# Transformer block with modulated inputs, dense and top-k sparse attention, MLP

A Trainium2 kernel in Tile, and a series of changes to it. Each change is traced through the code, then its result is given.

The kernel normalises and modulates 1024 tokens, then holds the transposed activations as high and low `F32R` halves in the 32 slots of `hpool`, so that `mm3` forms each product from three matmuls. Eight stick-breaking heads run as four pairs after the index scores, while the bitwise top-k search, the `dq` projections and the modulation chunks are interleaved with them through fixed lists such as `TK` and `DQ`. Eight sparse softmax heads follow, then the output projection, and a second set of pools holds the MLP. Scores sit in two-bank PSUM tiles placed by `zwin`, and outputs of the heads, but for the last sparse pair, pass through DRAM tiles. Dependencies between tiles order the engines, and each tag's `bufs` slots limit how far work runs ahead.

## The inputs

The reference program's inputs, by name, type and shape:

~~~text
x: float32 [1, 1024, 1024]
c: float32 [1, 1024]
w_mod: float32 [1, 1024, 6144]
b_mod: float32 [1, 6144]
g_attn: float32 [1, 1024]
w_in: float32 [1, 1024, 3272]
kv_norm_g: float32 [1, 128]
w_uv: float32 [1, 8, 128, 64]
g_out_a: float32 [1, 512]
g_out_b: float32 [1, 512]
w_out: float32 [1, 1024, 1024]
g_mlp: float32 [1, 1024]
w_up: float32 [1, 1024, 4096]
w_down: float32 [1, 4096, 1024]
rel_bias: float32 [32, 8]
g_final: float32 [1024]
~~~

## The kernel

This version passes the check below.

~~~python
from contextlib import ExitStack
import concourse.bass as bass
import concourse.tile as tile
from concourse import mybir
from concourse.masks import make_identity
from concourse._compat import with_exitstack
F32 = mybir.dt.float32
F32R = mybir.dt.float32r
BF16 = mybir.dt.bfloat16
I32 = mybir.dt.int32
AF = mybir.ActivationFunctionType
OP = mybir.AluOpType
PSUM = bass.MemoryType.PSUM
DRAM = bass.MemoryType.DRAM
P = 128
S = 1024
D = 1024
KT = 8
HD = 64
NB = 8
DFF = 4096
TOPK = 256
EPS = 1e-6
NEG = -1e30
LOW = -1e38
BIG = 3e38
C_Q, C_K, C_V, C_DQ, C_KV, C_IQ, C_IK = 0, 512, 1024, 1536, 2560, 2688, 3200
FFG = 4
DVE_BLOCKS, ACT_BLOCKS = (2, 3, 4, 5, 6), (7,)
TK0 = 2
DQ = [1] * 16 + [0] * 16
TK = [1, 1, 2] * 10 + [1, 1]
DBG = {}
@with_exitstack
def tile_trunk(ctx: ExitStack, tc: tile.TileContext, x, w_mod, w_in, w_uv, w_out, w_up, w_down,
               rel_bias, onehot, cT, b_modT, b_mod, g_attnT, g_mlpT, g_oT, kv_gT, g_final, out):
    nc = tc.nc
    V, A, G, T, SY = nc.vector, nc.scalar, nc.gpsimd, nc.tensor, nc.sync
    def dbg(name, ap):
        if name in DBG:
            SY.dma_start(DBG[name], ap)
    cp = ctx.enter_context(tc.tile_pool(name="const", bufs=1))
    hp = ctx.enter_context(tc.tile_pool(name="hpool", bufs=32))
    wp = ctx.enter_context(tc.tile_pool(name="wpool", bufs=2))
    dp = ctx.enter_context(tc.tile_pool(name="dram", bufs=1, space=DRAM))
    c_sb = cp.tile([P, 8], F32, name="c_sb")
    A.dma_start(c_sb, cT)
    bmT = cp.tile([P, 48], F32, name="bmT")
    A.dma_start(bmT, b_modT)
    gaT = cp.tile([P, 8], F32, name="gaT")
    A.dma_start(gaT, g_attnT)
    ident = cp.tile([P, P], F32, name="ident")
    make_identity(nc, ident)
    identb = cp.tile([P, P], BF16, name="identb")
    V.tensor_copy(identb, ident)
    ones = cp.tile([P, P], F32, name="ones")
    V.memset(ones, 1.0)
    mhalf = cp.tile([P, 1], F32, name="mhalf")
    V.memset(mhalf, -0.5)
    causal = cp.tile([P, P], BF16, name="causal")
    G.memset(causal, 0.0)
    G.affine_select(out=causal, in_=causal, compare_op=OP.is_gt, fill=NEG, base=0,
                    pattern=[[-1, P]], channel_multiplier=1)
    chunkm = cp.tile([P, P], BF16, name="chunkm")
    V.memset(chunkm, 0.0)
    V.memset(chunkm[0:64, 64:128], NEG)
    modT = cp.tile([P, 48], F32, name="modT")
    c_act = cp.tile([P, 8], F32, name="c_act")
    A.activation(c_act, c_sb, AF.Sigmoid)
    V.tensor_tensor(c_act, c_act, c_sb, op=OP.mult)
    def rstd(dst, ss, n):
        G.tensor_scalar(dst, ss, 1.0 / n, EPS, op0=OP.mult, op1=OP.add)
        G.tensor_tensor(dst, dst, mhalf[:, 0:1], op=OP.pow)
    def row_rstd(ps, cols, sqs, n, st):
        nt = sqs[0].shape[1] // P
        for j in range(nt):
            for t, sq in enumerate(sqs):
                T.matmul(cols[:, j:j + 1], sq[:, j * P:(j + 1) * P], ones[:, 0:1], start=t == 0, stop=t == len(sqs) - 1)
        V.tensor_scalar(st[:, 0:nt], cols[:, 0:nt], 1.0 / n, EPS, op0=OP.mult, op1=OP.add)
        G.tensor_tensor(st[:, 0:nt], st[:, 0:nt], mhalf[:, 0:1].to_broadcast([P, nt]), op=OP.pow)
        for j in range(nt):
            T.matmul(ps[:, j * P:(j + 1) * P], st[:, j:j + 1].to_broadcast([P, P]), ident, start=True, stop=True)
    def split(hi, lo, src, hi_eng=None, lo_eng=None):
        if hi_eng is V:
            V.tensor_copy(hi, src)
        else:
            A.activation(hi, src, AF.Copy)
        (lo_eng or V).tensor_tensor(lo, src, hi.bitcast(F32), op=OP.subtract)
    def load_split(shape, src, name, hi_tag=None, lo_tag=None, raw_tag=None, scale=None):
        hp_, ht, hb = hi_tag or (wp, "wh", 2)
        lp_, lt, lb = lo_tag or (wp, "wl", 2)
        rp_, rt, rb_ = raw_tag or (wp, "wr", 2)
        raw = rp_.tile(shape, F32, tag=rt, bufs=rb_, name=f"wr{name}")
        SY.dma_start(raw, src)
        hi = hp_.tile(shape, F32R, tag=ht, bufs=hb, name=f"wh{name}")
        lo = lp_.tile(shape, F32R, tag=lt, bufs=lb, name=f"wl{name}")
        if scale is not None:
            V.tensor_tensor(raw, raw, scale, op=OP.mult)
        A.activation(hi, raw, AF.Copy)
        G.tensor_tensor(lo, raw, hi.bitcast(F32), op=OP.subtract)
        return hi, lo
    def mm3(ps, ah, al, bh, bl, start, stop):
        T.matmul(ps, ah, bh, start=start, stop=False)
        T.matmul(ps, ah, bl, start=False, stop=False)
        T.matmul(ps, al, bh, start=False, stop=stop)
    scr = {n: dp.tile([P, S], F32, name=f"o_{n}") for n in range(8)}
    dqd = {h: dp.tile([P, S], F32, name=f"dq_{h}") for h in range(8)}
    biasd = dp.tile([8, 384], F32, name="biasd")
    x1d = dp.tile([S, D], F32, name="x1d")
    gated = {n: dp.tile([1, S], F32, name=f"gate_{n}") for n in (16, 40)}
    hTh, hTl = {}, {}
    widths = {b: P * (b + 1) for b in range(NB)}
    with ExitStack() as pctx:
        bp = pctx.enter_context(tc.tile_pool(name="bpool", bufs=1))
        pp = pctx.enter_context(tc.tile_pool(name="psb", bufs=1, space=PSUM))
        def ztile(name):
            return pp.tile([P, S], F32, tag="z", bufs=2, name=name)
        def pjtile(name):
            return pp.tile([P, 512], F32, tag="tr", bufs=3, name=name)
        def trtile(name):
            return pp.tile([P, 512], F32, tag="tr", bufs=3, name=name)
        def avtile(name):
            return pp.tile([P, 512], F32, tag="av", bufs=1, name=name)
        def big(name, dt=F32):
            return bp.tile([P, S], dt, tag="wkL", bufs=4, name=name)
        def wktile(name, n):
            if n > 512:
                return big(name)
            return bp.tile([P, 512], F32, tag="wkS", bufs=4, name=name)
        def qktile(name):
            return bp.tile([P, S], F32R, tag="qk", bufs=6, name=name)
        def kltile(name):
            return bp.tile([P, S], F32R, tag="kl", bufs=2, name=name)
        def vtile(name):
            return bp.tile([P, 2, 4, P], F32R, tag="va", bufs=5, name=name)
        def zwin(n):
            if n <= 512:
                return 0, [(0, n)]
            return 512 - n // 2, [(0, n // 2), (n // 2, n)]
        wi = w_in.rearrange("(kt p) n -> p kt n", p=P)
        def wsplit(c0, name, m=P):
            return load_split([P, KT, m], wi[:, :, c0:c0 + m], name)
        def proj(ps, w, hf, m=P, c0=0, c1=512, kts=range(KT)):
            hi, lo = w
            for kt in kts:
                mm3(ps, hi[:, kt, :m], lo[:, kt, :m], hTh[kt, hf][:, c0:c1], hTl[kt, hf][:, c0:c1],
                    kt == 0, kt == KT - 1)
        xs = []
        for tt in range(8):
            xt = big(f"x{tt}") if tt < 4 else bp.tile([P, S], F32, tag="va", bufs=5, name=f"x{tt}")
            SY.dma_start(xt, x[tt * P:(tt + 1) * P, :])
            xs.append(xt)
        w_ik = wsplit(C_IK, "ik", 72)
        w_iq = wsplit(C_IQ, "iq0")
        wm = w_mod.rearrange("(kt p) n -> p kt n", p=P)
        raws = {}
        for kt in range(KT):
            for ct in (kt, 8 + kt):
                for u in range(2):
                    raws[ct, u] = hp.tile([P, 4, P], F32, tag="h", name=f"wm{ct}_{u}")
                    SY.dma_start(raws[ct, u], wm[:, 4 * u:4 * u + 4, ct * P:(ct + 1) * P])
        xnT = {}
        for hf in range(2):
            for t4 in range(4):
                tt = hf * 4 + t4
                xt = xs[tt]
                st = bp.tile([P, 2], F32, tag="st", bufs=4, name=f"xst{tt}")
                jk = bp.tile([P, D], mybir.dt.uint8, tag="jka", bufs=1, name=f"xjk{tt}")
                A.activation(jk, xt, AF.Square, accum_out=st[:, 0:1])
                rstd(st[:, 1:2], st[:, 0:1], D)
                V.tensor_scalar(xt, xt, st[:, 1:2], None, op0=OP.mult)
            for kt in range(KT):
                ps = trtile(f"xT{hf}_{kt}")
                for t4 in range(4):
                    T.transpose(ps[:, t4 * P:(t4 + 1) * P], xs[hf * 4 + t4][:, kt * P:(kt + 1) * P], ident)
                if hf == 0:
                    xnT[kt] = qktile(f"xnT{kt}") if kt < 6 else kltile(f"xnT{kt}")
                dst = xnT[kt].bitcast(F32)[:, hf * 512:(hf + 1) * 512]
                if kt % 2:
                    A.activation(dst, ps, AF.Copy)
                else:
                    V.tensor_copy(dst, ps)
        A1 = cp.tile([P, 8], F32, name="A1")
        ikps = ztile("ikps")
        iqps = ztile("iqps")
        for kt in range(KT):
            acc = bp.tile([P, 2, P], F32, tag="wt", bufs=2, name=f"macc{kt}")
            for s_, ct in ((1, 8 + kt), (0, kt)):
                for k in range(KT):
                    r = raws[ct, k // 4][:, k % 4, :]
                    if k == 0:
                        V.tensor_scalar(acc[:, s_, :], r, c_act[:, 0:1], None, op0=OP.mult)
                    else:
                        V.scalar_tensor_tensor(acc[:, s_, :], r, c_act[:, k:k + 1], acc[:, s_, :], op0=OP.mult, op1=OP.add)
            ps = trtile(f"pm{kt}")
            for s_ in range(2):
                T.matmul(ps[:, s_:s_ + 1], acc[:, s_, :], ones[:, 0:1], start=True, stop=True)
            V.tensor_tensor(modT[:, kt:kt + 1], ps[:, 0:1], bmT[:, kt:kt + 1], op=OP.add)
            V.tensor_tensor(modT[:, 8 + kt:9 + kt], ps[:, 1:2], bmT[:, 8 + kt:9 + kt], op=OP.add)
            V.scalar_tensor_tensor(A1[:, kt:kt + 1], modT[:, 8 + kt:9 + kt], 1.0, gaT[:, kt:kt + 1],
                                   op0=OP.add, op1=OP.mult)
            for hf in range(2):
                hTh[kt, hf] = hp.tile([P, 512], F32R, tag="h", name=f"hh{kt}_{hf}")
                hTl[kt, hf] = hp.tile([P, 512], F32R, tag="h", name=f"hl{kt}_{hf}")
                src = xnT[kt].bitcast(F32)[:, hf * 512:(hf + 1) * 512]
                A.activation(hTh[kt, hf], src, AF.Identity, bias=modT[:, kt:kt + 1], scale=A1[:, kt:kt + 1])
                A.activation(src, src, AF.Identity, bias=modT[:, kt:kt + 1], scale=A1[:, kt:kt + 1])
                G.tensor_tensor(hTl[kt, hf], src, hTh[kt, hf].bitcast(F32), op=OP.subtract)
            for hf in range(2):
                proj(ikps[:72, hf * 512:(hf + 1) * 512], w_ik, hf, 72, kts=(kt,))
            for hf, c0 in ((0, 256), (1, 0)):
                proj(iqps[:, hf * 512 + c0:(hf + 1) * 512], w_iq, hf, P, c0, 512, kts=(kt,))
        dbg("hTh0", hTh[0, 0].bitcast(F32))
        kvg = cp.tile([P, 1], F32, name="kvg")
        SY.dma_start(kvg, kv_gT)
        rb = cp.tile([32, 8], F32, name="rb")
        SY.dma_start(rb, rel_bias)
        ikd = qktile("ikd")
        ikl = kltile("ikl")
        iwT = big("iwT")
        for hf in range(2):
            cs = slice(hf * 512, hf * 512 + 512)
            ps = ikps[:, cs]
            A.activation(ikd[0:64, cs], ps[0:64], AF.Copy)
            A.activation(ikd[64:128, cs], ps[0:64], AF.Copy)
            A.activation(iwT[64:72, cs], ps[64:72], AF.Copy)
            V.tensor_tensor(ikl[0:64, cs], ps[0:64], ikd[0:64, cs].bitcast(F32), op=OP.subtract)
            V.tensor_tensor(ikl[64:128, cs], ps[0:64], ikd[0:64, cs].bitcast(F32), op=OP.subtract)
        iw = cp.tile([P, NB, 8], F32, name="iw")
        ps = avtile("iwps")
        for b in range(2, NB):
            T.transpose(ps[:, b * 8:b * 8 + 8], iwT[64:72, b * P:(b + 1) * P], ident[64:72, 64:72])
        V.tensor_scalar(iw[:, 2:, :], ps[:, 16:64].rearrange("p (b j) -> p b j", j=8), 8.0 ** -0.5, None, op0=OP.mult)
        sc24 = bp.tile([P, S], F32, name="sc24")
        sc = {2: sc24[:, 0:384], 4: sc24[:, 384:1024]}
        for b in (3, 5, 6, 7):
            sc[b] = bp.tile([P, widths[b]], F32, name=f"sc{b}")
        def stack_q(ps, cs, te, to):
            A.activation(te[0:64, cs], ps[0:64], AF.Copy)
            A.activation(to[64:128, cs], ps[64:128], AF.Copy)
            V.tensor_tensor(te[64:128, cs], ps[0:64], te[0:64, cs].bitcast(F32), op=OP.subtract)
            V.tensor_tensor(to[0:64, cs], ps[64:128], to[64:128, cs].bitcast(F32), op=OP.subtract)
        def qk2(z, qs, kd, kl, par, qc, n, mask=False):
            r = slice(64 * par, 64 * par + 64)
            off, parts = zwin(n)
            for c0, c1 in parts:
                dst = z[:, off + c0:off + c1]
                last = mask and c1 == n
                T.matmul(dst, qs[:, qc], kd[:, c0:c1], start=True, stop=False)
                T.matmul(dst, qs[r, qc], kl[r, c0:c1], start=False, stop=not last)
                if last:
                    T.matmul(z[:, off + n - P:off + n], identb, causal, start=False, stop=True)
            return z[:, off:off + n]
        for t in range(4):
            te = qktile(f"iqe{t}")
            to = qktile(f"iqo{t}")
            w = wsplit(C_IQ + t * P, f"iq{t}") if t else None
            for hf, c0 in ((0, 256), (1, 0)):
                if t == 0:
                    ps = iqps[:, hf * 512:(hf + 1) * 512]
                else:
                    ps = pjtile(f"iq{t}_{hf}")
                    proj(ps[:, c0:512], w, hf, P, c0, 512)
                stack_q(ps[:, c0:512], slice(hf * 512 + c0, hf * 512 + 512), te, to)
            for par, qs in ((0, te), (1, to)):
                j = 2 * t + par
                for b in range(2, NB):
                    n = widths[b]
                    z = qk2(ztile(f"iz{j}_{b}"), qs, ikd, ikl, par, slice(b * P, (b + 1) * P), n)
                    r = wktile(f"ir{j}_{b}", n)
                    A.activation(r[:, :n], z, AF.Relu, scale=0.125)
                    if j == 0:
                        V.tensor_scalar(sc[b], r[:, :n], iw[:, b, 0:1], None, op0=OP.mult)
                    else:
                        V.scalar_tensor_tensor(sc[b], r[:, :n], iw[:, b, j:j + 1], sc[b], op0=OP.mult, op1=OP.add)
        for b in range(2, NB):
            V.memset(sc[b][0:64, widths[b] - 64:], LOW)
            dbg(f"sc{b}", sc[b])
        mk = {b: bp.tile([P, widths[b]], BF16, name=f"mk{b}") for b in range(2, NB)}
        where = {b: (0, j) for j, b in enumerate(DVE_BLOCKS)}
        where.update({b: (b, 0) for b in ACT_BLOCKS})
        thr, cnt, fb = {}, {}, {}
        for g in (0,) + ACT_BLOCKS:
            k = 1 if g else len(DVE_BLOCKS)
            thr[g] = cp.tile([P, k], I32, name=f"thr{g}")
            cnt[g] = cp.tile([P, k], F32, name=f"cnt{g}")
            fb[g] = cp.tile([P, k], I32, name=f"fb{g}")
            V.memset(thr[g], 0)
        def thr_of(b):
            g, j = where[b]
            return thr[g].bitcast(F32)[:, j:j + 1], cnt[g][:, j:j + 1]
        def count(b, op):
            t, c = thr_of(b)
            jk = bp.tile([P, S], mybir.dt.uint8, tag="jk", bufs=1, name=f"tk_jk{b}")
            V.tensor_scalar(jk[:, :widths[b]], sc[b], t, 0.5 - TOPK, op0=op, op1=OP.add, accum_out=c)
        def topk_step(i):
            for g in (0,) + ACT_BLOCKS:
                if g == 0:
                    for b in DVE_BLOCKS:
                        count(b, OP.is_ge)
                    V.tensor_scalar(fb[g], cnt[g].bitcast(I32), 31, i if i < 31 else 0, op1=OP.logical_shift_left,
                                    op0=OP.logical_shift_right if i < 31 else OP.arith_shift_right)
                    first = 1 << 30
                else:
                    jk = bp.tile([P, S], mybir.dt.uint8, tag="jka", bufs=1, name=f"tk_jka{g}")
                    A.activation(jk[:, :widths[g]], sc[g], AF.Sign, bias=thr[g].bitcast(F32), accum_out=cnt[g])
                    V.tensor_scalar(fb[g], cnt[g], 2 * TOPK - 1.5 - widths[g], 2.0 ** i if i < 31 else -1.0,
                                    op0=OP.is_lt, op1=OP.mult)
                    first = (1 << 30) | (-1 << 31)
                if i == 31:
                    V.tensor_scalar(thr[g], fb[g], 0, first, op0=OP.arith_shift_right, op1=OP.bitwise_xor)
                    continue
                V.scalar_tensor_tensor(thr[g], fb[g], (1 << i) >> 1, thr[g], op0=OP.bitwise_or, op1=OP.bitwise_xor)
        def topk_mask(b):
            n = widths[b]
            t, c = thr_of(b)
            eq = wktile(f"eq{b}", n)[:, :n]
            cs = wktile(f"cs{b}", n)[:, :n]
            if b in ACT_BLOCKS:
                V.tensor_scalar(t, t, -1.0, None, op0=OP.mult)
                nx = cp.tile([P, 2], F32, name=f"nx{b}")
                V.tensor_scalar(eq, sc[b], t, BIG, op0=OP.is_le, op1=OP.mult)
                V.tensor_tensor_reduce(cs, sc[b], eq, 1.0, BIG, OP.add, OP.min, nx[:, 0:1])
                jk = bp.tile([P, S], mybir.dt.uint8, tag="jk", bufs=1, name=f"tk_jn{b}")
                V.tensor_scalar(jk[:, :n], sc[b], nx[:, 0:1], 0.5 - TOPK, op0=OP.is_ge, op1=OP.add, accum_out=c)
                V.tensor_scalar(nx[:, 1:2], c, 0.0, None, op0=OP.is_gt)
                V.copy_predicated(t, nx[:, 1:2].bitcast(I32), nx[:, 0:1])
            count(b, OP.is_gt)
            V.tensor_scalar(c, c, -1.0, 0.5, op0=OP.mult, op1=OP.add)
            V.tensor_scalar(eq, sc[b], t, None, op0=OP.is_equal)
            V.tensor_tensor_scan(cs, eq, eq, 0.0, op0=OP.add, op1=OP.bypass)
            V.scalar_tensor_tensor(cs, cs, c, eq, op0=OP.is_le, op1=OP.mult)
            V.scalar_tensor_tensor(cs, sc[b], t, cs, op0=OP.is_gt, op1=OP.add)
            V.tensor_scalar(mk[b], cs, -1.0, -NEG, op0=OP.add, op1=OP.mult)
            dbg(f"mk{b}", mk[b])
        def mod_chunk(c):
            c0 = 2048 + 512 * c
            acc = wktile(f"m2acc{c}", 512)
            for k2 in range(4):
                raw = wp.tile([P, 2, 512], F32, tag="wr", bufs=2, name=f"m2raw{c}_{k2}")
                SY.dma_start(raw, wm[:, 2 * k2:2 * k2 + 2, c0:c0 + 512])
                G.tensor_tensor(raw, raw, c_act[:, 2 * k2:2 * k2 + 2].unsqueeze(2).to_broadcast([P, 2, 512]), op=OP.mult)
                if k2 == 0:
                    G.tensor_tensor(acc, raw[:, 0, :], raw[:, 1, :], op=OP.add)
                else:
                    G.tensor_tensor(acc, acc, raw[:, 0, :], op=OP.add)
                    G.tensor_tensor(acc, acc, raw[:, 1, :], op=OP.add)
            ps = pjtile(f"m2ps{c}")
            if c in (0, 1, 6, 7):
                row = wktile(f"m2row{c}", 512)[0:1, :]
                SY.dma_start(row, b_mod[None, c0:c0 + 512])
                T.matmul(ps[0:1, :], ones[:, 0:1], acc, start=True, stop=True)
                V.tensor_tensor(row, ps[0:1, :], row, op=OP.add)
                SY.dma_start(gated[16 if c < 2 else 40][:, (c % 2) * 512:(c % 2 + 1) * 512], row)
            else:
                for j in range(4):
                    T.matmul(ps[:, j:j + 1], acc[:, j * P:(j + 1) * P], ones[:, 0:1], start=True, stop=True)
                t0 = 16 + 4 * c
                V.tensor_tensor(modT[:, t0:t0 + 4], ps[:, 0:4], bmT[:, t0:t0 + 4], op=OP.add)
        va = {}
        def v_split(vt, ps):
            pv = ps.rearrange("p (u h d) -> p u h d", u=2, h=4)
            A.activation(vt[:, :, :, 0:64], pv, AF.Copy)
            V.tensor_tensor(vt[:, :, :, 64:128], pv, vt[:, :, :, 0:64].bitcast(F32), op=OP.subtract)
        def v_group(g):
            c0 = C_V + g * 256
            ws = [load_split([P, 4, 256], wi[:, 4 * k2:4 * k2 + 4, c0:c0 + 256], f"v{g}_{k2}") for k2 in range(2)]
            for t2 in range(4):
                vt = vtile(f"va{g}_{t2}")
                ps = pjtile(f"v{g}_{t2}")
                for u in range(2):
                    tt = 2 * t2 + u
                    hf, t0 = tt // 4, (tt % 4) * P
                    for kt in range(KT):
                        hi, lo = ws[kt // 4]
                        mm3(ps[:, u * 256:(u + 1) * 256], hTh[kt, hf][:, t0:t0 + P], hTl[kt, hf][:, t0:t0 + P],
                            hi[:, kt % 4, :], lo[:, kt % 4, :], kt == 0, kt == KT - 1)
                v_split(vt, ps)
                va[g, t2] = vt
        def av_pair(i, w0, w1, vs, hh, ot, par, nm):
            ps = avtile(f"av{nm}_{i}")
            nk = 2 * i + 2
            for k0 in range(0, nk, 2):
                tr = trtile(f"tr{nm}_{i}_{k0}")
                last = k0 + 1 == nk - 1
                for u in range(2):
                    kt = k0 + u
                    half = last and u == 1
                    if not half:
                        T.transpose(tr[:, u * 256:u * 256 + P], w0[:, kt * P:(kt + 1) * P], ident)
                    o = u * 256 + (0 if half else P)
                    T.transpose(tr[:, o:o + P], w1[:, kt * P:(kt + 1) * P], ident)
                n = 384 if last else 512
                wt = bp.tile([P, 2, 512], F32R, tag="wt", bufs=2, name=f"wt{nm}_{i}_{k0}")
                A.activation(wt[:, 0, :n], tr[:, :n], AF.Copy)
                V.tensor_tensor(wt[:, 1, :n], tr[:, :n], wt[:, 0, :n].bitcast(F32), op=OP.subtract)
                for u in range(2):
                    kt = k0 + u
                    half = last and u == 1
                    dst = ps[:, P:256] if half else ps[:, 0:256]
                    vv = vs[kt // 2][:, kt % 2, hh, :]
                    for l in range(2):
                        rhs = wt[:, l, 256:384] if half else wt[:, l, u * 256:(u + 1) * 256]
                        T.matmul(dst, vv, rhs, start=kt == 0 and l == 0, stop=half and l == 1)
            tmp = bp.tile([64, 256], F32, tag="ot2", bufs=2, name=f"tm{nm}_{i}")
            A.activation(tmp, ps[64:128, 0:256], AF.Copy)
            V.tensor_tensor(ot[64 * par:64 * par + 64, i * 256:(i + 1) * 256], ps[0:64, 0:256], tmp, op=OP.add)
        def sb_project(pr):
            r = {}
            def start_q():
                r["w"] = wsplit(C_Q + pr * P, f"q{pr}")
                r["qe"], r["qo"] = qktile(f"qe{pr}"), qktile(f"qo{pr}")
            def half_q(hf):
                ps = pjtile(f"q{pr}_{hf}")
                proj(ps, r["w"], hf)
                stack_q(ps, slice(hf * 512, hf * 512 + 512), r["qe"], r["qo"])
            def start_k():
                r["w"] = wsplit(C_K + pr * P, f"k{pr}")
                r["ke"], r["ko"], r["kl"] = qktile(f"ke{pr}"), qktile(f"ko{pr}"), kltile(f"kl{pr}")
            def half_k(hf):
                ke, ko, kl = r["ke"], r["ko"], r["kl"]
                cs = slice(hf * 512, hf * 512 + 512)
                ps = pjtile(f"k{pr}_{hf}")
                proj(ps, r["w"], hf)
                for p0 in (0, 64):
                    A.activation(ke[p0:p0 + 64, cs], ps[0:64], AF.Copy)
                    A.activation(ko[p0:p0 + 64, cs], ps[64:128], AF.Copy)
                V.tensor_tensor(kl[0:64, cs], ps[0:64], ke[0:64, cs].bitcast(F32), op=OP.subtract)
                V.tensor_tensor(kl[64:128, cs], ps[64:128], ko[64:128, cs].bitcast(F32), op=OP.subtract)
            steps = [lambda: (start_q(), half_q(0)), lambda: half_q(1), None, None,
                     lambda: (start_k(), half_k(0)), lambda: half_k(1)]
            return r, steps
        def sb_weights(h, i, r):
            par = h % 2
            q, k = (r["qo"], r["ko"]) if par else (r["qe"], r["ke"])
            ws = []
            for b in (2 * i, 2 * i + 1):
                n = widths[b]
                z = qk2(ztile(f"sz{h}_{b}"), q, k, r["kl"], par, slice(b * P, (b + 1) * P), n, True)
                be = wktile(f"be{h}_{b}", n)
                m = wktile(f"m{h}_{b}", n)
                A.activation(m[:, :n], z, AF.Sigmoid, scale=-0.125)
                A.activation(be[:, :n], z, AF.Sigmoid, scale=0.125)
                V.tensor_tensor_scan(m[:, :n][:, ::-1], m[:, :n][:, ::-1], m[:, :n][:, ::-1], 1.0,
                                     op0=OP.mult, op1=OP.bypass)
                G.tensor_tensor(be[:, :n - 1], be[:, :n - 1], m[:, 1:n], op=OP.mult)
                ws.append(be)
            return ws
        kv = {}
        def kv_start():
            kv["w"] = wsplit(C_KV, "kv")
            kv["h"] = bp.tile([P, S], F32R, tag="sc24", name="kvh")
            kv["l"] = bp.tile([P, S], F32R, tag="sc7", name="kvl")
        def kv_half(hf):
            cs = slice(hf * 512, hf * 512 + 512)
            ps = pjtile(f"kv{hf}")
            proj(ps, kv["w"], hf)
            sq = wktile(f"kvsq{hf}", 512)
            kf = wktile(f"kvf{hf}", 512)
            A.activation(sq, ps, AF.Square)
            A.activation(kf, ps, AF.Copy)
            st = bp.tile([P, 4], F32, tag="st", bufs=4, name=f"kvst{hf}")
            rs = pjtile(f"kvrs{hf}")
            row_rstd(rs, avtile(f"kvss{hf}"), [sq], P, st)
            V.scalar_tensor_tensor(kf, kf, kvg[:, 0:1], rs, op0=OP.mult, op1=OP.mult)
            split(kv["h"][:, cs], kv["l"][:, cs], kf, A, G)
        def bias_table():
            oh = wktile("oh", 512)
            SY.dma_start(oh[0:32, 0:384], onehot)
            ps = avtile("bias")
            T.matmul(ps[0:8, 0:384], rb, oh[0:32, 0:384], start=True, stop=True)
            fb8 = wktile("fb8", 512)
            V.tensor_copy(fb8[0:8, 0:384], ps[0:8, 0:384])
            SY.dma_start(biasd, fb8[0:8, 0:384])
        vb = {}
        def vb_group(g):
            hi, lo = load_split([P, 4, 64], w_uv[4 * g:4 * g + 4].rearrange("h r d -> r h d"), f"u{g}")
            hi2, lo2 = hi.rearrange("p h d -> p (h d)"), lo.rearrange("p h d -> p (h d)")
            for t2 in range(4):
                vt = vtile(f"vb{g}_{t2}")
                ps = pjtile(f"vb{g}_{t2}")
                for u in range(2):
                    cs = slice((2 * t2 + u) * P, (2 * t2 + u + 1) * P)
                    mm3(ps[:, u * 256:(u + 1) * 256], kv["h"][:, cs], kv["l"][:, cs], hi2, lo2, True, True)
                v_split(vt, ps)
                vb[g, t2] = vt
        nbs = {}
        dqw = {}
        def dq_half(h, hf):
            if hf == 0:
                dqw[h] = wsplit(C_DQ + h * P, f"dq{h}")
            ps = pjtile(f"dq{h}_{hf}")
            proj(ps, dqw[h], hf)
            f = wktile(f"dqf{h}_{hf}", 512)
            A.activation(f, ps, AF.Copy, scale=P ** -0.5)
            SY.dma_start(dqd[h][:, hf * 512:(hf + 1) * 512], f)
        def ds_load(h):
            r = {}
            r["ql"] = qktile(f"dql{h}")
            raw = bp.tile([P, S], F32, tag="qk", bufs=6, name=f"dqr{h}")
            SY.dma_start(raw, dqd[h])
            r["qh"] = qktile(f"dqh{h}")
            split(r["qh"], r["ql"], raw, A, G)
            if h % 2 == 0:
                nb = bp.tile([P, 2, 256], F32, tag="sc6" if h % 4 else "sc5", name=f"nb{h}")
                src = bass.AP(tensor=biasd.tensor, offset=biasd[h:h + 1, 0:1].offset, ap=[[1, P], [384, 2], [1, 256]])
                SY.dma_start(nb, src)
                nbs[h], nbs[h + 1] = nb[:, 0, ::-1], nb[:, 1, ::-1]
            r["nb"] = nbs[h]
            return r
        def ds_weights(h, i, r):
            qh, ql, nb = r["qh"], r["ql"], r["nb"]
            near2 = bp.tile([P, 2, 256], F32, tag="wkS", bufs=4, name=f"nr{h}_{i}")
            ws = []
            for u in range(2):
                b = 2 * i + u
                n = widths[b]
                zt = ztile(f"dz{h}_{b}")
                qc = slice(b * P, (b + 1) * P)
                off, parts = zwin(n)
                for c0, c1 in parts:
                    mm3(zt[:, off + c0:off + c1], qh[:, qc], ql[:, qc], kv["h"][:, c0:c1], kv["l"][:, c0:c1], True, True)
                z = zt[:, off:off + n]
                nf = max(0, n - 256)
                nn = n - nf
                near = near2[:, u, :]
                if b == 0:
                    G.tensor_tensor(near[:, :P], nb[:, P:], chunkm, op=OP.add)
                elif b == 1:
                    G.tensor_copy(near[:, :P], nb[:, :P])
                    G.tensor_tensor(near[:, P:], nb[:, P:], chunkm, op=OP.add)
                else:
                    G.tensor_tensor(near, nb, mk[b][:, nf:], op=OP.add)
                st = bp.tile([P, 4], F32, tag="st", bufs=4, name=f"dst{h}_{b}")
                l = wktile(f"dl{h}_{b}", n)[:, :n]
                V.tensor_tensor_reduce(l[:, nf:], z[:, nf:], near[:, :nn], -1.0, 3e38, OP.add, OP.min, st[:, 0:1])
                mx = st[:, 0:1]
                if nf:
                    V.tensor_tensor_reduce(l[:, :nf], z[:, :nf], mk[b][:, :nf], -1.0, mx, OP.add, OP.min, st[:, 1:2])
                    mx = st[:, 1:2]
                A.activation(l, l, AF.Exp, bias=mx, scale=-1.0, accum_out=st[:, 2:3])
                V.reciprocal(st[:, 3:4], st[:, 2:3])
                V.tensor_scalar(l, l, st[:, 3:4], None, op0=OP.mult)
                ws.append(l)
            return ws
        def ds_finish(h, i, ws):
            ot = ots[4 + h // 2]
            av_pair(i, ws[0], ws[1], [vb[h // 4, t] for t in range(4)], h % 4, ot, h % 2, f"d{h}")
            if h % 2 and h < 7 and i == order[-1]:
                SY.dma_start(scr[4 + h // 2], ot)
                dbg(f"ob{h // 2}", ot)
        order = (3, 1, 2, 0)
        r, steps = sb_project(0)
        v_group(0)
        for s_ in steps:
            if s_:
                s_()
        tk = iter([lambda i=i: topk_step(i) for i in range(31, -1, -1)] + [lambda b=b: topk_mask(b) for b in range(2, NB)])
        def topk_some(n):
            for _ in range(n):
                s_ = next(tk, None)
                if s_:
                    s_()
        topk_some(TK0)
        dqi = iter(range(16))
        bias_table()
        cur = {0: r}
        ots = {}
        pending = None
        def sb_finish(h, i, ws):
            av_pair(i, ws[0], ws[1], [va[h // 4, t] for t in range(4)], h % 4, ots[h // 2], h % 2, f"s{h}")
            if h % 2 and i == order[-1]:
                SY.dma_start(scr[h // 2], ots[h // 2])
                dbg(f"oa{h // 2}", ots[h // 2])
        for pr in range(4):
            cur[pr + 1], steps = sb_project(pr + 1) if pr < 3 else (None, [None] * 6)
            ots[pr] = bp.tile([P, S], F32, tag="ot", bufs=1, name=f"ota{pr}")
            k = 0
            for h in (2 * pr, 2 * pr + 1):
                for i in order:
                    ws = sb_weights(h, i, cur[pr])
                    if pending:
                        sb_finish(*pending)
                    pending = (h, i, ws)
                    if pr == 2 and k == 0:
                        v_group(1)
                    topk_some(TK[8 * pr + k])
                    if k < 6 and steps[k]:
                        steps[k]()
                    for _ in range(DQ[8 * pr + k]):
                        n_ = next(dqi)
                        dq_half(n_ // 2, n_ % 2)
                    if k in (2, 7):
                        mod_chunk(2 * pr + (k == 7))
                    if pr == 3 and k in (2, 4):
                        if k == 2:
                            kv_start()
                        kv_half(k // 4)
                    k += 1
        sb_finish(*pending)
        topk_some(99)
        oh_, ol_ = {}, {}
        def htile(name, dt=F32R):
            return hp.tile([P, 512], dt, tag="h", name=name)
        def norm_cols(cols, sqs, n):
            for j in range(n):
                for t, sq in enumerate(sqs):
                    T.matmul(cols[:, j:j + 1], sq[:, j * P:(j + 1) * P], ones[:, 0:1], start=t == 0, stop=t == len(sqs) - 1)
        of_ = {}
        def load_o(kt, hf):
            of_[kt, hf] = htile(f"of{kt}_{hf}", F32)
            SY.dma_start(of_[kt, hf], scr[kt][:, hf * 512:(hf + 1) * 512])
        def norm_a(hf):
            sqs = []
            for kt in range(4):
                load_o(kt, hf)
                sqs.append(htile(f"sqa{kt}_{hf}", F32))
                A.activation(sqs[kt], of_[kt, hf], AF.Square)
            rs = pjtile(f"rsa{hf}")
            st = bp.tile([P, 4], F32, tag="st", bufs=4, name=f"nst{hf}")
            row_rstd(rs, pjtile(f"ssa{hf}"), sqs, 512, st)
            for kt in range(4):
                raw = of_[kt, hf]
                V.scalar_tensor_tensor(raw, raw, goT[:, kt:kt + 1], rs, op0=OP.mult, op1=OP.mult)
                oh_[kt, hf], ol_[kt, hf] = htile(f"oh{kt}_{hf}"), htile(f"ol{kt}_{hf}")
                split(oh_[kt, hf], ol_[kt, hf], raw, A, G)
        sqb = {}
        def part_b(kt, hf):
            load_o(kt, hf)
            sq = htile(f"sqb{kt}_{hf}", F32)
            A.activation(sq, of_[kt, hf], AF.Square)
            if hf in sqb:
                G.tensor_tensor(sqb[hf], sqb[hf], sq, op=OP.add)
            else:
                sqb[hf] = sq
        def norm_b(i):
            hf, c0 = i // 2, (i % 2) * 256
            ts = slice(c0, c0 + 256)
            sq = bp.tile([P, 256], F32, tag="ot2", bufs=2, name=f"sq7_{i}")
            o7 = ots[7][:, i * 256:(i + 1) * 256]
            A.activation(sq, o7, AF.Square)
            rs = pjtile(f"rsb{i}")
            st = bp.tile([P, 4], F32, tag="st", bufs=4, name=f"nstb{i}")
            row_rstd(rs[:, 0:256], rs[:, 508:512], [sqb[hf][:, ts], sq], 512, st)
            for kt in range(4, 8):
                raw = o7 if kt == 7 else of_[kt, hf][:, ts]
                V.scalar_tensor_tensor(raw, raw, goT[:, kt:kt + 1], rs[:, 0:256], op0=OP.mult, op1=OP.mult)
                if (kt, hf) not in oh_:
                    oh_[kt, hf], ol_[kt, hf] = htile(f"oh{kt}_{hf}"), htile(f"ol{kt}_{hf}")
                split(oh_[kt, hf][:, ts], ol_[kt, hf][:, ts], raw, A, G)
        wo = {}
        def wo_load(kt):
            va_, qk_ = (bp, "va", 5), (bp, "qk", 6)
            hi_tag = {0: (wp, "wh", 2), 7: (bp, "sc24", 1)}.get(kt, qk_ if kt < 4 else va_)
            lo_tag = {0: (wp, "wl", 2), 6: (bp, "wt", 2), 7: (bp, "sc7", 1)}.get(kt, qk_ if kt < 4 else va_)
            wo[kt] = load_split([P, D], w_out[kt * P:(kt + 1) * P, :], f"o{kt}", hi_tag, lo_tag, (bp, "kl", 2), gate0)
        h2h, h2l = {}, {}
        def out_tile(tt):
            hf, c0 = tt // 4, (tt % 4) * P
            z = ztile(f"wo{tt}")
            xt = big(f"xr{tt}")
            SY.dma_start(xt, x[tt * P:(tt + 1) * P, :])
            for kt in range(KT):
                hi, lo = wo[kt]
                for ch in range(2):
                    cs = slice(ch * 512, ch * 512 + 512)
                    mm3(z[:, cs], oh_[kt, hf][:, c0:c0 + P], ol_[kt, hf][:, c0:c0 + P], hi[:, cs], lo[:, cs],
                        kt == 0, kt == KT - 1)
            V.tensor_tensor(xt, z, xt, op=OP.add)
            SY.dma_start(x1d[tt * P:(tt + 1) * P, :], xt)
            dbg(f"x1_{tt}", xt)
            st = bp.tile([P, 4], F32, tag="st", bufs=4, name=f"h2st{tt}")
            jk = bp.tile([P, D], mybir.dt.uint8, tag="jka", bufs=1, name=f"x1jk{tt}")
            A.activation(jk, xt, AF.Square, accum_out=st[:, 0:1])
            rstd(st[:, 1:2], st[:, 0:1], D)
            V.tensor_scalar(xt, xt, st[:, 1:2], None, op0=OP.mult)
            return xt
        def h2_pair(i, xs):
            hf, c0 = i // 2, (i % 2) * 256
            ts = slice(c0, c0 + 256)
            for k2 in range(4):
                ps = trtile(f"x2T{i}_{k2}")
                full = wktile(f"h2f{i}_{k2}", 512)
                for u in range(2):
                    kt = 2 * k2 + u
                    for t in range(2):
                        T.transpose(ps[:, u * 256 + t * P:u * 256 + (t + 1) * P], xs[t][:, kt * P:(kt + 1) * P], ident)
                for u in range(2):
                    kt = 2 * k2 + u
                    if (kt, hf) not in h2h:
                        h2h[kt, hf], h2l[kt, hf] = htile(f"h2h{kt}_{hf}"), htile(f"h2l{kt}_{hf}")
                    f = full[:, u * 256:(u + 1) * 256]
                    A.activation(f, ps[:, u * 256:(u + 1) * 256], AF.Identity, bias=modT[:, 24 + kt:25 + kt],
                                 scale=A2[:, kt:kt + 1])
                    split(h2h[kt, hf][:, ts], h2l[kt, hf][:, ts], f, V, G if u else V)
        vb_group(0)
        r = ds_load(0)
        gmT = cp.tile([P, 8], F32, name="gmT")
        SY.dma_start(gmT, g_mlpT)
        goT = cp.tile([P, 8], F32, name="goT")
        SY.dma_start(goT, g_oT)
        A2 = cp.tile([P, 8], F32, name="A2")
        V.scalar_tensor_tensor(A2, modT[:, 32:40], 1.0, gmT, op0=OP.add, op1=OP.mult)
        gate0 = kltile("gate0").bitcast(F32)
        SY.dma_start(gate0, gated[16].to_broadcast([P, D]))
        pending = None
        for h in range(8):
            nxt = ds_load(h + 1) if h < 7 else None
            if h % 2 == 0:
                ots[4 + h // 2] = bp.tile([P, S], F32, tag="ot", bufs=1, name=f"otb{h}")
            for k, i in enumerate(order if h < 7 else (3, 2, 1, 0)):
                ws = ds_weights(h, i, r)
                if pending:
                    ds_finish(*pending)
                    if pending[0] == 7:
                        norm_b(pending[1])
                pending = (h, i, ws)
                if h == 4 and k == 0:
                    vb_group(1)
                if h in (1, 2) and k == 2:
                    norm_a(h - 1)
                if h in (3, 5, 7) and k < 2:
                    if h < 7 or True:
                        part_b({3: 4, 5: 5, 7: 6}[h], 1 - k)
                if h == 6 and k in (1, 2):
                    wo_load(k - 1)
                if h == 7 and k == 0:
                    wo_load(2)
            r = nxt
        ds_finish(*pending)
        norm_b(0)
        for kt in range(3, 8):
            wo_load(kt)
        prev = None
        for i in (3, 2, 1, 0):
            xs = [out_tile(2 * i), out_tile(2 * i + 1)]
            if prev:
                h2_pair(*prev)
            prev = (i, xs)
        h2_pair(*prev)
    with ExitStack() as pctx:
        gp = pctx.enter_context(tc.tile_pool(name="gpool", bufs=1, reuse_waits="tile"))
        pp = pctx.enter_context(tc.tile_pool(name="psc", bufs=1, space=PSUM, reuse_waits="tile"))
        def ptile(name):
            return pp.tile([P, 512], F32, tag="p1", bufs=4, name=name)
        x1 = {}
        gate3 = gp.tile([P, D], F32, tag="gate", bufs=1, name="gate3")
        SY.dma_start(gate3, gated[40].to_broadcast([P, D]))
        wu = w_up.rearrange("(kt p) n -> p kt n", p=P)
        gfin = gp.tile([P, D], F32, tag="gate", bufs=1, name="gfin")
        SY.dma_start(gfin, g_final[None, :].to_broadcast([P, D]))
        NG = DFF // P // FFG
        for fg in range(NG):
            uh, ul, wdh, wdl = {}, {}, {}, {}
            for f in range(FFG):
                ft = fg * FFG + f
                wuh, wul = load_split([P, KT, P], wu[:, :, ft * P:(ft + 1) * P], f"up{ft}")
                uh[f] = gp.tile([P, S], F32R, tag="g4", bufs=16, name=f"uh{ft}")
                ul[f] = gp.tile([P, S], F32R, tag="g4", bufs=16, name=f"ul{ft}")
                for hf in (1, 0):
                    cs = slice(hf * 512, hf * 512 + 512)
                    ps = ptile(f"up{ft}_{hf}")
                    for kt in range(KT):
                        mm3(ps, wuh[:, kt, :], wul[:, kt, :], h2h[kt, hf], h2l[kt, hf], kt == 0, kt == KT - 1)
                    r = gp.tile([P, 512], F32, tag="sq", bufs=2, name=f"r{ft}_{hf}")
                    A.activation(r, ps, AF.Relu)
                    V.scalar_tensor_tensor(r, ps, 0.0, r, op0=OP.max, op1=OP.mult)
                    split(uh[f][:, cs], ul[f][:, cs], r)
                wdh[f], wdl[f] = load_split([P, D], w_down[ft * P:(ft + 1) * P, :], f"d{ft}",
                                            (gp, "g4", 16), (gp, "g4", 16), (gp, "wr", 2), gate3)
            for tt in (4, 5, 6, 7, 0, 1, 2, 3):
                if fg == 0:
                    x1[tt] = gp.tile([P, D], F32, name=f"x1_{tt}")
                    SY.dma_start(x1[tt], x1d[tt * P:(tt + 1) * P, :])
                for ch in range(2):
                    cs = slice(ch * 512, ch * 512 + 512)
                    ps = pp.tile([P, 512], F32, tag="p2", bufs=4, name=f"dn{fg}_{tt}_{ch}")
                    for f in range(FFG):
                        c0 = tt * P
                        mm3(ps, uh[f][:, c0:c0 + P], ul[f][:, c0:c0 + P], wdh[f][:, cs], wdl[f][:, cs],
                            f == 0, f == FFG - 1)
                    V.tensor_tensor(x1[tt][:, cs], ps, x1[tt][:, cs], op=OP.add)
                if fg == NG - 1:
                    st = gp.tile([P, 2], F32, tag="st2", bufs=4, name=f"fst{tt}")
                    y = gp.tile([P, D], F32, tag="wr", bufs=2, name=f"y{tt}")
                    A.activation(y, x1[tt], AF.Square, accum_out=st[:, 0:1])
                    rstd(st[:, 1:2], st[:, 0:1], D)
                    V.scalar_tensor_tensor(y, x1[tt], st[:, 1:2], gfin, op0=OP.mult, op1=OP.mult)
                    SY.dma_start(out[tt * P:(tt + 1) * P, :], y)
def _onehot():
    import math
    import numpy as np
    rel = 127 - np.arange(384, dtype=np.int64)
    n = np.abs(rel)
    nf = np.maximum(n, 8).astype(np.float32)
    large = 8 + (np.log(nf / np.float32(8)) / np.float32(math.log(16.0)) * np.float32(8)).astype(np.int32)
    bucket = np.where(rel > 0, 16, 0) + np.where(n < 8, n, np.minimum(large, 15))
    m = (np.arange(32)[:, None] == bucket[None, :]).astype(np.float32)
    m[15] -= 1.0
    return m
def _layouts(i):
    import numpy as np
    cols = lambda a: np.asarray(a).reshape(-1, 128).T
    return {
        "x": np.asarray(i["x"])[0], "w_mod": np.asarray(i["w_mod"])[0], "w_in": np.asarray(i["w_in"])[0],
        "w_uv": np.asarray(i["w_uv"])[0], "w_out": np.asarray(i["w_out"])[0], "w_up": np.asarray(i["w_up"])[0],
        "w_down": np.asarray(i["w_down"])[0], "rel_bias": np.asarray(i["rel_bias"]), "onehot": _onehot(),
        "cT": cols(i["c"]), "b_modT": cols(i["b_mod"]), "b_mod": np.asarray(i["b_mod"])[0],
        "g_attnT": cols(i["g_attn"]), "g_mlpT": cols(i["g_mlp"]),
        "g_oT": np.concatenate([cols(i["g_out_a"]), cols(i["g_out_b"])], axis=1),
        "kv_gT": cols(i["kv_norm_g"]), "g_final": np.asarray(i["g_final"]),
    }
def kernel(**inputs):
    import numpy as _np
    import concourse.bacc as _bacc
    import concourse.tile as _tile
    from concourse import mybir as _mybir
    from concourse.bass_utils import run_bass_kernel_spmd as _run
    nc = _bacc.Bacc("TRN2", target_bir_lowering=False, num_devices=1)
    arrays, args = {}, {}
    for name, a in _layouts(inputs).items():
        a = _np.ascontiguousarray(a)
        arrays[f"in_{name}_dram"] = a
        args[name] = nc.dram_tensor(f"in_{name}_dram", a.shape, _mybir.dt.from_np(a.dtype), kind="ExternalInput").ap()
    o = nc.dram_tensor("out_0_dram", (S, D), _mybir.dt.float32, kind="ExternalOutput").ap()
    with _tile.TileContext(nc, schedule_with_timeline_sim=True) as tc:
        tile_trunk(tc, out=o, **args)
    r = _run(nc, [arrays], core_ids=[0])
    return r.results[0]["out_0_dram"].reshape(1, S, D)
~~~

## The check

Each version is built for the chip and then run in the instruction-level simulator with its race detector on. The run must end, and the outputs must be finite and agree with the reference within bounds. A version can fail by a data race (a PSUM bank conflict among them), a semaphore race, a deadlock, NaN or inf, wrong values, a read of memory that it has not written, or a refusal by the build. The simulator fills memory that was never written with NaN and refuses most reads of bytes that still belong to an earlier tile. Tile gives a tile its slot at its first write; tiles of one tag take their slots in the order in which the code first writes them, while other ready work may be reordered; a deadlock over slots is found when the kernel is built.

## Change 1, to the kernel above

~~~diff
--- before.py
+++ after.py
@@ -86,15 +86,18 @@
         else:
             A.activation(hi, src, AF.Copy)
         (lo_eng or V).tensor_tensor(lo, src, hi.bitcast(F32), op=OP.subtract)
-    def load_split(shape, src, name, hi_tag=None, lo_tag=None, raw_tag=None, scale=None):
-        hp_, ht, hb = hi_tag or (wp, "wh", 2)
-        lp_, lt, lb = lo_tag or (wp, "wl", 2)
-        rp_, rt, rb_ = raw_tag or (wp, "wr", 2)
-        raw = rp_.tile(shape, F32, tag=rt, bufs=rb_, name=f"wr{name}")
-        SY.dma_start(raw, src)
-        hi = hp_.tile(shape, F32R, tag=ht, bufs=hb, name=f"wh{name}")
-        lo = lp_.tile(shape, F32R, tag=lt, bufs=lb, name=f"wl{name}")
-        if scale is not None:
+    def load_split(shape, src, name, hi_tag=(None, "wh", 2), lo_tag=(None, "wl", 3), scale=None, raw_tag=None):
+        hp_, ht, hb = hi_tag
+        lp_, lt, lb = lo_tag
+        lo = (lp_ or wp).tile(shape, F32R, tag=lt, bufs=lb, name=f"wl{name}")
+        hi = (hp_ or wp).tile(shape, F32R, tag=ht, bufs=hb, name=f"wh{name}")
+        if scale is None:
+            SY.dma_start(lo, src.bitcast(F32R))
+            raw = lo.bitcast(F32)
+        else:
+            rp_, rt, rb_ = raw_tag
+            raw = rp_.tile(shape, F32, tag=rt, bufs=rb_, name=f"wr{name}")
+            SY.dma_start(raw, src)
             V.tensor_tensor(raw, raw, scale, op=OP.mult)
         A.activation(hi, raw, AF.Copy)
         G.tensor_tensor(lo, raw, hi.bitcast(F32), op=OP.subtract)
@@ -165,7 +168,7 @@
                 tt = hf * 4 + t4
                 xt = xs[tt]
                 st = bp.tile([P, 2], F32, tag="st", bufs=4, name=f"xst{tt}")
-                jk = bp.tile([P, D], mybir.dt.uint8, tag="jka", bufs=1, name=f"xjk{tt}")
+                jk = bp.tile([P, D], BF16, tag="jka", bufs=1, name=f"xjk{tt}")
                 A.activation(jk, xt, AF.Square, accum_out=st[:, 0:1])
                 rstd(st[:, 1:2], st[:, 0:1], D)
                 V.tensor_scalar(xt, xt, st[:, 1:2], None, op0=OP.mult)
@@ -302,7 +305,7 @@
                                     op0=OP.logical_shift_right if i < 31 else OP.arith_shift_right)
                     first = 1 << 30
                 else:
-                    jk = bp.tile([P, S], mybir.dt.uint8, tag="jka", bufs=1, name=f"tk_jka{g}")
+                    jk = bp.tile([P, S], BF16, tag="jka", bufs=1, name=f"tk_jka{g}")
                     A.activation(jk[:, :widths[g]], sc[g], AF.Sign, bias=thr[g].bitcast(F32), accum_out=cnt[g])
                     V.tensor_scalar(fb[g], cnt[g], 2 * TOPK - 1.5 - widths[g], 2.0 ** i if i < 31 else -1.0,
                                     op0=OP.is_lt, op1=OP.mult)
@@ -335,9 +338,9 @@
             dbg(f"mk{b}", mk[b])
         def mod_chunk(c):
             c0 = 2048 + 512 * c
-            acc = wktile(f"m2acc{c}", 512)
+            acc = bp.tile([P, 512], F32, tag="macc", bufs=1, name=f"m2acc{c}")
             for k2 in range(4):
-                raw = wp.tile([P, 2, 512], F32, tag="wr", bufs=2, name=f"m2raw{c}_{k2}")
+                raw = wp.tile([P, 2, 512], F32, tag="wl", bufs=3, name=f"m2raw{c}_{k2}")
                 SY.dma_start(raw, wm[:, 2 * k2:2 * k2 + 2, c0:c0 + 512])
                 G.tensor_tensor(raw, raw, c_act[:, 2 * k2:2 * k2 + 2].unsqueeze(2).to_broadcast([P, 2, 512]), op=OP.mult)
                 if k2 == 0:
@@ -497,8 +500,8 @@
         def ds_load(h):
             r = {}
             r["ql"] = qktile(f"dql{h}")
-            raw = bp.tile([P, S], F32, tag="qk", bufs=6, name=f"dqr{h}")
-            SY.dma_start(raw, dqd[h])
+            raw = r["ql"].bitcast(F32)
+            SY.dma_start(r["ql"], dqd[h].bitcast(F32R))
             r["qh"] = qktile(f"dqh{h}")
             split(r["qh"], r["ql"], raw, A, G)
             if h % 2 == 0:
@@ -652,8 +655,8 @@
         def wo_load(kt):
             va_, qk_ = (bp, "va", 5), (bp, "qk", 6)
             hi_tag = {0: (wp, "wh", 2), 7: (bp, "sc24", 1)}.get(kt, qk_ if kt < 4 else va_)
-            lo_tag = {0: (wp, "wl", 2), 6: (bp, "wt", 2), 7: (bp, "sc7", 1)}.get(kt, qk_ if kt < 4 else va_)
-            wo[kt] = load_split([P, D], w_out[kt * P:(kt + 1) * P, :], f"o{kt}", hi_tag, lo_tag, (bp, "kl", 2), gate0)
+            lo_tag = {0: (wp, "wl", 3), 4: (wp, "wl", 3), 7: (bp, "sc7", 1)}.get(kt, qk_ if kt < 4 else va_)
+            wo[kt] = load_split([P, D], w_out[kt * P:(kt + 1) * P, :], f"o{kt}", hi_tag, lo_tag, gate0, (bp, "kl", 2))
         h2h, h2l = {}, {}
         def out_tile(tt):
             hf, c0 = tt // 4, (tt % 4) * P
@@ -670,7 +673,7 @@
             SY.dma_start(x1d[tt * P:(tt + 1) * P, :], xt)
             dbg(f"x1_{tt}", xt)
             st = bp.tile([P, 4], F32, tag="st", bufs=4, name=f"h2st{tt}")
-            jk = bp.tile([P, D], mybir.dt.uint8, tag="jka", bufs=1, name=f"x1jk{tt}")
+            jk = bp.tile([P, D], BF16, tag="jka", bufs=1, name=f"x1jk{tt}")
             A.activation(jk, xt, AF.Square, accum_out=st[:, 0:1])
             rstd(st[:, 1:2], st[:, 0:1], D)
             V.tensor_scalar(xt, xt, st[:, 1:2], None, op0=OP.mult)
@@ -767,7 +770,7 @@
                     V.scalar_tensor_tensor(r, ps, 0.0, r, op0=OP.max, op1=OP.mult)
                     split(uh[f][:, cs], ul[f][:, cs], r)
                 wdh[f], wdl[f] = load_split([P, D], w_down[ft * P:(ft + 1) * P, :], f"d{ft}",
-                                            (gp, "g4", 16), (gp, "g4", 16), (gp, "wr", 2), gate3)
+                                            (gp, "g4", 16), (gp, "g4", 16), gate3, (gp, "wr", 2))
             for tt in (4, 5, 6, 7, 0, 1, 2, 3):
                 if fg == 0:
                     x1[tt] = gp.tile([P, D], F32, name=f"x1_{tt}")
~~~

The change lands unscaled weights and `dqd` directly in the `F32R` tile that later holds the low part, removes `wpool`'s `wr`, gives `wl` three slots and moves some `wo_load` tiles. Two things are to be checked: whether the `SY` queue may issue a `dma_start` into an `F32R` destination, and whether `wl`, `va` and `qk` have enough slots for all tiles live together.

`w_ik = wsplit(C_IK, "ik", 72)` is the first weight load, and `wsplit` passes no `scale`. `load_split` therefore takes the branch `if scale is None:` and issues `SY.dma_start(lo, src.bitcast(F32R))`, where `lo` was requested as `F32R`. The Trainium skill's page "DMA: Bandwidth & Descriptors" states that a float32r source is read as float32, so a float32r destination always counts as a cast, and that casting belongs to GpSimd-issued DMAs, enforced at build time. Naming `F32R` on both sides does not make a plain copy, and `SY` is a hardware-descriptor queue. The build refuses this line.

Every `wl` request now names three buffers. In `wo_load`, `va` holds five tiles of five, `qk` six of six, and `wl` the low parts of 0 and 4. Slots are assigned after the whole code is traced, so these counts never come into play.

`SY.dma_start(r["ql"], dqd[h].bitcast(F32R))` in `ds_load` has the same fault, but it is first reached after the pair loop, far behind `w_ik`.

Verdict: the build refuses it.

Result: the version was refused by the build.

~~~text
ValueError: only gpsimd can initiate dmas that cast (dtypes that differ, or float32r to float32r), but attempted to cast in_=AP(tensor=DRamTensorHandle(name='in_w_in_dram', shape=VecI64([1024, 3272]), dtype=dt.float32r, base_partition=0, manual_sbuf_range=None, manual_base_name=None, donated_from=None), offset=3200, ap=[[3272, 128], [418816, 8], [1, 72]], const_val=None, runtime_checks=(), dep_tracking_offset=None) to out=AP(tensor=Tile(name='wlik_137', shape=VecI64([128, 8, 72]), dtype=dt.float32r, base_partition=0, manual_sbuf_range=None, manual_base_name=None, donated_from=None), offset=0, ap=[[576, 128], [72, 8], [1, 72]], const_val=None, runtime_checks=(), dep_tracking_offset=None)
  line 830, in kernel: tile_trunk(tc, out=o, **args)
  line 156, in tile_trunk: w_ik = wsplit(C_IK, "ik", 72)
[cut]
~~~

## Change 2, to the kernel above

~~~diff
--- before.py
+++ after.py
@@ -302,7 +302,7 @@
                                     op0=OP.logical_shift_right if i < 31 else OP.arith_shift_right)
                     first = 1 << 30
                 else:
-                    jk = bp.tile([P, S], mybir.dt.uint8, tag="jka", bufs=1, name=f"tk_jka{g}")
+                    jk = bp.tile([P, S], BF16, tag="jka", bufs=1, name=f"tk_jka{g}")
                     A.activation(jk[:, :widths[g]], sc[g], AF.Sign, bias=thr[g].bitcast(F32), accum_out=cnt[g])
                     V.tensor_scalar(fb[g], cnt[g], 2 * TOPK - 1.5 - widths[g], 2.0 ** i if i < 31 else -1.0,
                                     op0=OP.is_lt, op1=OP.mult)
@@ -335,9 +335,9 @@
             dbg(f"mk{b}", mk[b])
         def mod_chunk(c):
             c0 = 2048 + 512 * c
-            acc = wktile(f"m2acc{c}", 512)
+            acc = bp.tile([P, 512], F32, tag="macc", bufs=1, name=f"m2acc{c}")
             for k2 in range(4):
-                raw = wp.tile([P, 2, 512], F32, tag="wr", bufs=2, name=f"m2raw{c}_{k2}")
+                raw = wp.tile([P, 2, 512], F32, tag="wl", bufs=3, name=f"m2raw{c}_{k2}")
                 SY.dma_start(raw, wm[:, 2 * k2:2 * k2 + 2, c0:c0 + 512])
                 G.tensor_tensor(raw, raw, c_act[:, 2 * k2:2 * k2 + 2].unsqueeze(2).to_broadcast([P, 2, 512]), op=OP.mult)
                 if k2 == 0:
~~~

The change makes the top-k `Sign` scratch `BF16`, gives `mod_chunk`'s accumulator its own tag `macc`, and moves its raw loads from `wr` to `wl` with `bufs=3`. Two things are to be checked: whether `wl` can be requested with three buffers here while `load_split` requests two, and whether the pools still fit in SBUF with `wr` kept and `macc` and the wider `jka` added.

`w_ik = wsplit(C_IK, "ik", 72)` enters `load_split` with no `lo_tag`, so `lp_, lt, lb = lo_tag or (wp, "wl", 2)` requests `wl` of `wpool` with two buffers. All tiles of one tag in a pool share one set of `bufs` slots, so a tag has a single buffer count. With `pr` 0 and `k` 2, `mod_chunk(2 * pr + (k == 7))` makes its first request for `raw` from the same pool with `tag="wl", bufs=3`. Three contradicts the two already set, and the build stops at that request.

A second fault lies in the sizes. Per partition, the printed tiles of the const, `hpool`, `wpool` and `bpool` pools come to 2,976 + 65,536 + 24,576 + 119,680 = 212,768 bytes. The Trainium skill's page "SBUF — State Buffer" leaves about 208 KiB. `jka` grows by 1,024 bytes and `macc` adds 2,048, while `wr` stays, so 215,840 bytes are asked for even with `wl` kept at two slots. Addresses are assigned only after all code is traced, so the buffer count is met first.

Verdict: the build refuses it.

Result: the version was refused by the build.

~~~text
AssertionError: In a pool, same tags must have the same bufs, align_bytes and offset, but bufs 3 != 2 or align_bytes 32 != 32 or offset None != None for wl
  line 827, in kernel: tile_trunk(tc, out=o, **args)
  line 594, in tile_trunk: mod_chunk(2 * pr + (k == 7))
  line 340, in mod_chunk: raw = wp.tile([P, 2, 512], F32, tag="wl", bufs=3, name=f"m2raw{c}_{k2}")
~~~

## Change 3, to the kernel above

~~~diff
--- before.py
+++ after.py
@@ -28,7 +28,15 @@
 FFG = 4
 DVE_BLOCKS, ACT_BLOCKS = (2, 3, 4, 5, 6), (7,)
 TK0 = 2
-DQ = [1] * 16 + [0] * 16
+OTB = 1
+DEPTH = 1
+TRB, AVB = 3, 1
+DSL = 1
+NBK = 0
+PS_ACT, PS_POOL = (), (0, 1, 2, 3, 4, 5, 6)
+MI = [2] * 8
+MS = [0] * 2 + [1] * 30
+DQ = [1] * 12 + [0] * 12 + [1, 0] * 4
 TK = [1, 1, 2] * 10 + [1, 1]
 DBG = {}
 @with_exitstack
@@ -53,7 +61,7 @@
     make_identity(nc, ident)
     identb = cp.tile([P, P], BF16, name="identb")
     V.tensor_copy(identb, ident)
-    ones = cp.tile([P, P], F32, name="ones")
+    ones = cp.tile([P, 1], F32, name="ones")
     V.memset(ones, 1.0)
     mhalf = cp.tile([P, 1], F32, name="mhalf")
     V.memset(mhalf, -0.5)
~~~

The change adds several constants that nothing reads yet, shrinks `ones` to one column, and moves the last four `dq_half` calls to the final pair of heads. Two things are to be checked: whether every use of `ones` reads column 0 only, and whether the moved `dq_half` calls share the `wh`, `wl` and `wkS` slots with `kv_start`, `kv_half` and `mod_chunk` without a circular wait.

`row_rstd`, `norm_cols`, the first modulation loop and the column branch of `mod_chunk` all pass `ones[:, 0:1]` as moving operand, and the row branch passes `ones[:, 0:1]` as stationary operand. `V.memset(ones, 1.0)` fills that column. The broadcast in `row_rstd` uses `st` and `ident`, so no line reads another column.

`DQ` has 32 entries and 16 ones, matching `dqi`. The moved calls fall in `pr` 3 at `k` 0, 2, 4 and 6. In `wh` and `wl`, with two slots each, the weights of `dq` head 6 arrive at `k` 0 and are last read at `k` 2, ahead of `kv_start`. Head 7 loads at `k` 4 beside `kv["w"]`, which makes two.

At these `k`, `i` is 3 or 2, so the pending score tiles exceed 512 columns and sit in `wkL`; `sb_finish(*pending)` has already read the earlier pair. At `k` 2, the fullest, `wkS` serves `f`, then `acc` and `row`, then `sq` and `kf`, the fifth in a slot that an earlier tile frees. Every claim, in `wr` and `tr` too, waits only on readers earlier in the code, so no circle forms. `ds_load` reads `dqd` after the loop.

Verdict: it passes the check.

Result: the version passed the check.
